# A change to a kernel

A Trainium2 kernel in Tile. Each change is traced through the code before it is run; then its result is given, and at the end why.

## The inputs

From the reference program:

~~~python
D_MODEL = 1024
BATCH = 1
SEQ = 512
DEPTH = 2
DEC_BATCH = 8
DEC_SEQ = 8
PAST_LEN = 1024
PAGE_SIZE = 128
N_MIXERS = 2
N_LRU = (DEPTH + 1) // 2
N_ATT = DEPTH // 2
D_RNN = (3 * D_MODEL) // 2
N_BLOCKS = 16
BLOCK_W = D_RNN // N_BLOCKS
CONV_W = 4
LRU_C = 8.0
N_HEADS = 16
HEAD_DIM = D_MODEL // N_HEADS
D_ATT = N_HEADS * HEAD_DIM
WINDOWS = (128, 512, 2048)
DILATIONS = (1, 4, 16)
N_GROUPS = 3
QKV_W = 3 * N_GROUPS * D_ATT
ATT_SCALE = HEAD_DIM ** -0.5
NEG_INF = -1e30
EPS = 1e-6
kernel_name = "hybrid_rglru_dilated_swa_adaln_step"
_drawn_inputs = setup_inputs
def setup_inputs(seed: int = 0) -> dict:
    key = jax.random.key(seed)
    ks = jax.random.split(key, 32)
    nrm = lambda k, shape, s: jax.random.normal(k, shape, jnp.float32) * s
    buf_lens = [min(w, PAST_LEN) for w in WINDOWS]
    lam = jax.random.uniform(ks[20], (N_LRU, D_RNN), jnp.float32, 0.9, 0.999)
    return {
        "x_prompt": nrm(ks[0], (BATCH, SEQ, D_MODEL), 1.0),
        "x_sample": nrm(ks[1], (DEC_BATCH, DEC_SEQ, D_MODEL), 1.0),
        "state_conv": nrm(ks[2], (N_LRU, DEC_BATCH, CONV_W - 1, D_RNN), 0.5),
        "state_h": nrm(ks[3], (N_LRU, DEC_BATCH, D_RNN), 0.5),
        "cache_kv_g0": nrm(ks[4], (N_ATT, DEC_BATCH, buf_lens[0], 2, N_HEADS, HEAD_DIM), 1.0),
        "cache_kv_g1": nrm(ks[5], (N_ATT, DEC_BATCH, buf_lens[1], 2, N_HEADS, HEAD_DIM), 1.0),
        "cache_kv_g2": nrm(ks[6], (N_ATT, DEC_BATCH, buf_lens[2], 2, N_HEADS, HEAD_DIM), 1.0),
        "c_prompt": nrm(ks[7], (BATCH, D_MODEL), 1.0),
        "c_sample": nrm(ks[8], (DEC_BATCH, D_MODEL), 1.0),
        "norm_g": 1.0 + nrm(ks[9], (DEPTH, D_MODEL), 0.02),
        "ada_w": nrm(ks[10], (DEPTH, D_MODEL, 3 * D_MODEL), 0.3 * D_MODEL ** -0.5),
        "ada_b": nrm(ks[11], (DEPTH, 3 * D_MODEL), 0.02),
        "final_g": 1.0 + nrm(ks[12], (D_MODEL,), 0.02),
        "lru_w_in": nrm(ks[13], (N_LRU, D_MODEL, 2 * D_RNN), D_MODEL ** -0.5),
        "lru_conv_w": nrm(ks[14], (N_LRU, CONV_W, D_RNN), CONV_W ** -0.5),
        "lru_conv_b": nrm(ks[15], (N_LRU, D_RNN), 0.02),
        "lru_wa": nrm(ks[16], (N_LRU, N_BLOCKS, BLOCK_W, BLOCK_W), BLOCK_W ** -0.5),
        "lru_ba": nrm(ks[17], (N_LRU, D_RNN), 0.02),
        "lru_wx": nrm(ks[18], (N_LRU, N_BLOCKS, BLOCK_W, BLOCK_W), BLOCK_W ** -0.5),
        "lru_bx": nrm(ks[19], (N_LRU, D_RNN), 0.02),
        "lru_lambda": jnp.log(lam) - jnp.log1p(-lam),
        "lru_w_out": nrm(ks[21], (N_LRU, D_RNN, D_MODEL), D_RNN ** -0.5),
        "att_w_in": nrm(ks[22], (N_ATT, D_MODEL, QKV_W + D_ATT), D_MODEL ** -0.5),
        "att_w_out": nrm(ks[23], (N_ATT, D_ATT, D_MODEL), D_ATT ** -0.5),
    }
def setup_inputs(seed=0):
    import zlib
    import numpy as np
    out = dict(_drawn_inputs(seed))
    spreads = {}
    factors = {'cache_kv_g0': 3.777,
     'cache_kv_g1': 8.0,
     'cache_kv_g2': 8.0,
     'norm_g': 2.765,
     'final_g': 2.881,
     'lru_ba': 8.0,
     'lru_bx': 8.0}
    for name, (base, spread) in spreads.items():
        noise = np.random.default_rng([zlib.crc32(name.encode()), seed]).standard_normal(out[name].shape)
        drawn = base * np.exp(spread * noise) if base else spread * noise
        out[name] = __import__('jax').numpy.asarray(drawn.astype(out[name].dtype))
    for name, factor in factors.items():
        out[name] = (out[name] * factor).astype(out[name].dtype)
    return out
~~~

## The kernel

This version passes the check below. Parts that the changes do not touch are left out, as marked.

~~~python
from contextlib import ExitStack
import numpy as np
import concourse.bass as bass
import concourse.tile as tile
from concourse import mybir
from concourse._compat import with_exitstack
F32 = mybir.dt.float32
F32R = mybir.dt.float32r
AF = mybir.ActivationFunctionType
ALU = mybir.AluOpType
AX = mybir.AxisListType
PSUM = bass.MemoryType.PSUM
DRAM = bass.MemoryType.DRAM
DM = 1024
NT = 576
NP = 512
CHUNKS = ((0, 256), (256, 576))
DR = 1536
# ... lines 19 to 24 left out
S_OFF = {"g0": 0, "new": 128, "g1": 224, "g2": 736}
S_W = 1248
def shape_consts():
    neg = np.float32(-1e30)
    p = np.arange(128)
    eye = np.eye(128, dtype=np.float32)
# ... lines 31 to 34 left out
    small = np.concatenate([eye, sel], axis=1)
    r, s = p // 32, p % 32
    tabp = np.zeros((128, 1536), np.float32)
    for B in range(4):
        tq = (128 * B + 4 * s + r)[:, None]
        k0 = []
        for b in ([B - 1, B] if B else [B]):
            k0.append(128 * b + p)
        tk0 = np.concatenate(k0)[None, :]
# ... lines 44 to 54 left out
    same, tn = (c32 // 8) == b4, c32 % 8
# ... lines 56 to 65 left out
    return np.ascontiguousarray(small), np.ascontiguousarray(tab)
@with_exitstack
def kernel_body(
    ctx: ExitStack,
    tc: tile.TileContext,
    x_prompt, x_sample, state_conv, state_h, cache0, cache1, cache2,
    c_prompt, c_sample, norm_g, ada_w, ada_b, final_g,
    lru_w_in, lru_conv_w, lru_conv_b, lru_wa, lru_ba, lru_wx, lru_bx, lru_lambda, lru_w_out,
    att_w_in, att_w_out, c_small, c_tab,
    y_prompt, y_sample, p_conv, p_h, p_kv0, p_kv1, p_kv2, s_conv, s_h, s_kv0, s_kv1, s_kv2,
):
    nc = tc.nc
    V, S, G, T = nc.vector, nc.scalar, nc.gpsimd, nc.tensor
    base = ctx.enter_context(tc.tile_pool(name="base", bufs=1))
    wp = ctx.enter_context(tc.tile_pool(name="wp", bufs=2))
    ps = ctx.enter_context(tc.tile_pool(name="ps", bufs=1, space=PSUM))
    dram = ctx.enter_context(tc.tile_pool(name="dram", bufs=1, space=DRAM))
    def bank(tag, bufs, name):
        return ps.tile([128, 512], F32, name=name, tag=tag, bufs=bufs)
    mm_bank = lambda: bank("mm", 3, "mm")
    tp_bank = lambda: bank("tp", 2, "tp")
# ... lines 87 to 157 stand in the diff
        t = pool.tile([128, n], F32, name="nt")
        V.tensor_scalar(v, ms, 1.0 / DM, EPS, ALU.mult, ALU.add)
        S.activation(y, v, AF.Sqrt)
        V.reciprocal(y, y)
        V.tensor_tensor(t, y, y, ALU.mult)
# ... lines 163 to 255 stand in the diff
    l2 = lp.tile([128, 12], F32, name="l2")
    V.tensor_scalar(la, lamT, -1.0, None, ALU.mult)
    V.tensor_tensor(lz, la, lamT, ALU.max)
    S.activation(lz, lz, AF.Exp, scale=-1.0)
    V.tensor_scalar(lw, lz, 2.0, None, ALU.add)
    V.reciprocal(lw, lw)
    V.tensor_tensor(lw, lw, lz, ALU.mult)
    V.tensor_tensor(l2, lw, lw, ALU.mult)
    V.tensor_scalar(lz, l2, 1.0 / 19.0, None, ALU.mult)
    for n in (17, 15, 13, 11, 9, 7, 5, 3):
        V.scalar_tensor_tensor(lz, lz, 1.0 / n, l2, ALU.add, ALU.mult)
# ... lines 267 to 402 stand in the diff
        V.scalar_tensor_tensor(dst[:, cs], pt[:, 0:256], modT[0][:, 16 + m, 0:1], x[:, cs], ALU.mult, ALU.add)
# ... lines 404 to 451 stand in the diff
    nc.scalar.dma_start(tab, c_tab)
    tabp, tabs, hmask = tab[:, 0:1536], tab[:, 1536:2784], tab[:, 2784:3040]
    ysel, slr = tab[:, 3040:3072], tab[:, 3072:3076]
    y = ap.tile([128, 8, NT], F32, name="y")
    QB = ap.tile([128, 3, 2, 8, 32], F32, name="QB")
    G.memset(QB, 0.0)
    PT12 = [ap.tile([128, 4, 2, 128], F32, name=f"PT12{i}") for i in range(2)]
    for t in PT12:
        G.memset(t, 0.0)
    caches = (cache0, cache1, cache2)
    p_kv = (p_kv0, p_kv1, p_kv2)
    s_kv = (s_kv0, s_kv1, s_kv2)
    flip = [0]
    def evac(dst, src):
        flip[0] ^= 1
        if flip[0]:
            S.activation(dst, src, AF.Copy)
        else:
            V.tensor_copy(dst, src)
# ... lines 471 to 483 stand in the diff
        hp = 2 * hq + hpi
        q, k, tok = [], [], []
# ... lines 486 to 492 stand in the diff
                    if c == 0:
                        S.activation(dst[:, cs], pt[:, 0:256], AF.Copy, scale=0.125)
                    else:
                        order = "p (b s r) -> p b r s" if g == 0 else "p (r b s) -> p b r s"
                        evac(dst.rearrange(order, b=4, r=4)[:, 2 * half:2 * half + 2],
                             pt[:, 0:256].rearrange("p (b r s) -> p b r s", b=2, r=4))
                    if half and c == 0:
                        for e in range(2):
                            hl = 2 * hpi + e
                            V.tensor_scalar(QB[64 * e:64 * e + 64, g, hpi, :, 8 * hl:8 * hl + 8],
# ... lines 503 to 509 stand in the diff
                if c == 1:
                    k.append(dst)
                hd = slice(128 * hp, 128 * hp + 128)
                if g == 0:
                    if c == 2:
                        tp = tp_bank()
                        for b in range(4):
                            T.transpose(tp[:, 128 * b:128 * b + 128], dst[:, 128 * b:128 * b + 128], eye)
                        t = t512("tok", 5)
                        evac(t, tp)
                        tok.append(t)
                        kn = t[:, 384:512]
                    else:
                        tp = tp_bank()
                        T.transpose(tp[:, 0:128], dst[:, 384:512], eye)
                        kn = ap.tile([128, 128], F32, name="kn", tag="kn", bufs=2)
                        evac(kn, tp[:, 0:128])
                    nc.gpsimd.dma_start(p_kv0[0, 0].rearrange("t c h d -> t c (h d)")[:, c - 1, hd], kn)
                else:
                    tp = tp_bank()
                    for r in range(4):
                        T.transpose(tp[:, 128 * r:128 * r + 128], dst[:, 128 * r:128 * r + 128], eye)
                    t = t512("tok", 5)
                    evac(t, tp)
# ... lines 534 to 536 left out
                    if c == 2:
                        tok.append(t)
        return q, k, tok
    def prompt_att(hp, q, k, tok):
        PT0 = [ap.tile([128, 896], F32, name="PT0", tag="PT0", bufs=2) for _ in range(2)]
        for B in range(4):
            w0, w1 = (256 if B else 128), 32 * (B + 1)
            W = w0 + 2 * w1
            for hh in range(2):
                rows_ = slice(64 * hh, 64 * hh + 64)
                sc = sc_bank()
                T.matmul(sc[:, 0:w0], q[0][rows_, 128 * B:128 * B + 128],
                         k[0][rows_, 128 * (B + 1) - w0:128 * (B + 1)], start=True, stop=True)
                for g in (1, 2):
                    for r in range(4):
                        T.matmul(sc[32 * r:32 * r + 32, w0 + (g - 1) * w1:w0 + g * w1],
                                 q[g][rows_, 128 * B + 32 * r:128 * B + 32 * r + 32],
                                 k[g][rows_, 128 * r:128 * r + w1], start=True, stop=True, skip_group_check=True)
                p = t512("p", 2)
                nm = ap.tile([128, 3], F32, name="nm", tag="nm", bufs=4)
                V.scalar_tensor_tensor(p[:, 0:W], tabp[:, WOFF[B]:WOFF[B] + W], SLOPES[2 * hp + hh], sc[:, 0:W],
                                       ALU.mult, ALU.add)
                V.tensor_reduce(nm[:, 0:1], p[:, 0:W], axis=AX.X, op=ALU.max, negate=True)
                S.activation(p[:, 0:W], p[:, 0:W], AF.Exp, bias=nm[:, 0:1], accum_out=nm[:, 1:2])
                V.reciprocal(nm[:, 2:3], nm[:, 1:2])
                V.tensor_scalar(p[:, 0:W], p[:, 0:W], nm[:, 2:3], None, ALU.mult)
                tp = tp_bank()
                for i in range(w0 // 128):
                    T.transpose(tp[:, 128 * i:128 * i + 128], p[:, 128 * i:128 * i + 128], eye)
                for g in (1, 2):
                    T.transpose(tp[0:w1, 128 + 128 * g:256 + 128 * g], p[:, w0 + (g - 1) * w1:w0 + g * w1], eye)
                c0 = 256 * B + 128 - w0 if B else 0
# ... lines 569 to 585 left out
    def kv_new(hq, KVN):
        KVt = ap.tile([96, 2, 2, 256], F32, name="KVt", tag="KVt", bufs=1)
        for kv in range(2):
            tp = tp_bank()
            for bg in range(2):
                for hpi in range(2):
                    c0 = 256 * bg + 128 * hpi
# ... lines 593 to 600 left out
    def load_cache(g, kv, hp, b):
# ... lines 602 to 607 left out
        else:
            src = cache2[0, b, :, kv].rearrange("(s c e) h d -> e s c (h d)", s=64, e=2)
# ... lines 610 to 612 left out
    def sample_att(hq, bg, KVN, KVt):
# ... lines 614 to 655 left out
        S.activation(Sb, Sb, AF.Exp, bias=nm[:, 0:1], accum_out=nm[:, 1:2])
        V.reciprocal(nm[:, 2:3], nm[:, 1:2])
        pT = ap.tile([128, 10, 128], F32, name="pT", tag="pT", bufs=1)
        tp = tp_bank()
        T.transpose(tp[:, 0:128], Sb[:, 0:128], eye)
        T.transpose(tp[0:96, 128:256], Sb[:, 128:224], eye)
        evac(pT[:, 0], tp[:, 0:128])
        evac(pT[0:96, 1], tp[0:96, 128:256])
        for g in (1, 2):
            tp = tp_bank()
            for c in range(4):
                c0 = S_OFF[f"g{g}"] + 128 * c
                T.transpose(tp[:, 128 * c:128 * c + 128], Sb[:, c0:c0 + 128], eye)
            evac(pT[:, 4 * g - 2:4 * g + 2], tp.rearrange("p (c q) -> p c q", c=4))
        pv = pv_bank()
        T.matmul(pv[:, 0:256], pT[0:96, 1], KVt[:, 1, bg], start=True, stop=False, skip_group_check=True)
        for hpi in range(2):
            cs = slice(128 * hpi, 128 * hpi + 128)
            vr = load_cache(0, 1, 2 * hq + hpi, 4 * bg)
            for b in range(4):
                T.matmul(pv[32 * b:32 * b + 32, cs], pT[:, 0, 32 * b:32 * b + 32], vr[:, b],
                         start=False, stop=False, skip_group_check=True)
            for g in (1, 2):
                vr = [load_cache(g, 1, 2 * hq + hpi, 4 * bg + b) for b in range(4)]
                for c in range(4):
                    for b in range(4):
                        T.matmul(pv[32 * b:32 * b + 32, cs], pT[:, 4 * g - 2 + c, 32 * b:32 * b + 32], vr[b][:, c],
                                 start=False, stop=(g == 2 and c == 3 and hpi == 1), skip_group_check=True)
        ym = ap.tile([128, 256], F32, name="ym", tag="ym", bufs=2)
        V.scalar_tensor_tensor(ym, pv[:, 0:256], nm[:, 2:3], hmask, ALU.mult, ALU.mult)
        tp = tp_bank()
        for hpi in range(2):
            T.matmul(tp[:, 32 * hpi:32 * hpi + 32], ym[:, 128 * hpi:128 * hpi + 128], ysel, start=True, stop=True)
        ys = y[:, 2 * hq:2 * hq + 2, NP + 32 * bg:NP + 32 * bg + 32]
# ... lines 690 to 698 left out
    for m in range(8):
        split(y[:, m], hH[:, m], hL[:, m])
    att.close()
    fp = ctx.enter_context(tc.tile_pool(name="fin", bufs=1))
    fg = fp.tile([128, DM], F32, name="fg")
    nc.scalar.dma_start(fg, final_g.rearrange("(o d) -> o d", o=1).broadcast_to([128, DM]))
    yt = fp.tile([128, 5, DM], F32, name="ytok")
    for m in range(8):
        W = load_w(att_w_out[0, :, 128 * m:128 * (m + 1)], 8)
        xr = fp.tile([128, NT], F32, name="xr1", tag="xr1", bufs=2)
        nc.scalar.dma_start(xr, xs_dram[1][:, m])
        yf = fp.tile([128, NT], F32, name="yf", tag="yf", bufs=2)
        def fevac(half, pt):
            dst = yf[:, 256 * half:256 * half + 256].rearrange("p (b s r) -> p b r s", b=2, r=4)
            S.activation(dst, pt[:, 0:256].rearrange("p (b r s) -> p b r s", b=2, r=4), AF.Copy,
                         scale=modT[1][:, 16 + m, 0:1])
# ... lines 715 to 721 stand in the diff
            T.transpose(a[:, 128 * i:128 * i + 128], yf[:, 128 * i:128 * i + 128], eye)
        T.transpose(b[0:64, 0:128], yf[:, NP:], eye)
        evac(yt[:, 0:4, fs], a.rearrange("p (i f) -> p i f", i=4))
        evac(yt[0:64, 4, fs], b[0:64, 0:128])
    fs0 = fp.tile([128, 5], F32, name="fs0")
    fr = fp.tile([128, 5], F32, name="fr")
    V.memset(fs0, 1.0)
    for i in range(5):
        n = 128 if i < 4 else 64
        o = fp.tile([128, DM], F32, name="fo", tag="fo", bufs=3)
        S.activation(o[0:n], yt[0:n, i], AF.Square, accum_out=fs0[0:n, i:i + 1])
    rsqrt(fp, fs0, fr)
    for i in range(5):
        n = 128 if i < 4 else 64
        o = fp.tile([128, DM], F32, name="fo", tag="fo", bufs=3)
        V.scalar_tensor_tensor(o[0:n], yt[0:n, i], fr[0:n, i:i + 1], fg[0:n], ALU.mult, ALU.mult)
# ... lines 738 to 741 left out
_INS = ['x_prompt', 'x_sample', 'state_conv', 'state_h', 'cache_kv_g0', 'cache_kv_g1', 'cache_kv_g2',
        'c_prompt', 'c_sample', 'norm_g', 'ada_w', 'ada_b', 'final_g', 'lru_w_in', 'lru_conv_w', 'lru_conv_b',
        'lru_wa', 'lru_ba', 'lru_wx', 'lru_bx', 'lru_lambda', 'lru_w_out', 'att_w_in', 'att_w_out']
# ... lines 745 to 748 left out
def kernel(**inputs):
# ... lines 750 to 756 left out
    small, tab = shape_consts()
    for name, a in [(n, inputs[n]) for n in _INS] + [("c_small", small), ("c_tab", tab)]:
        a = _np.ascontiguousarray(a)
        arrays[f"in_{name}_dram"] = a
        args.append(nc.dram_tensor(f"in_{name}_dram", a.shape, _mybir.dt.from_np(a.dtype), kind="ExternalInput").ap())
    for i, shape in enumerate(_OUTS):
        args.append(nc.dram_tensor(f"out_{i}_dram", shape, _mybir.dt.float32, kind="ExternalOutput").ap())
# ... lines 764 to 767 left out
~~~

## The check

Each version is built for the chip and then run in the instruction-level simulator with its race detector on. The run must end, and the outputs must be finite and agree with the reference within bounds. A version can fail by a data race, a semaphore race, a deadlock, NaN or inf, wrong values, a read of memory that it has not written, or a refusal by the build. The simulator fills memory that was never written with NaN and refuses most reads of bytes that still belong to an earlier tile. Tile gives a tile its slot at its first write; tiles of one tag take their slots in the order in which the code first writes them, while other ready work may be reordered; a deadlock over slots is found when the kernel is built.

## Change 1, to the kernel above

~~~diff
--- before.py
+++ after.py
@@ -87,71 +87,102 @@
     sc_bank = lambda: bank("sc", 2, "sc")
     pv_bank = lambda: bank("pv", 1, "pv")
     small = base.tile([128, 138], F32, name="small")
-    nc.sync.dma_start(small, c_small)
     eye, sel = small[:, 0:128], small[:, 128:138]
     ones = base.tile([128, 128], F32, name="ones")
-    V.memset(ones, 1.0)
     hH = base.tile([128, 8, NT], F32R, name="hH")
     hL = base.tile([128, 8, NT], F32R, name="hL")
     modT = [base.tile([128, 24, 10], F32, name=f"mod{l}") for l in range(2)]
-    vecT = base.tile([128, 112], F32, name="vecT")
-    adabT = base.tile([128, 48], F32, name="adabT")
-    h0T = base.tile([128, 8, 12], F32, name="h0T")
-    cvT = base.tile([128, 24, 12], F32, name="cvT")
-    cT = base.tile([128, 8, 32], F32, name="cT")
     xs_dram = [dram.tile([128, 8, NT], F32, name=f"xres{l}") for l in range(2)]
+    lsm = ExitStack()
+    lsp = lsm.enter_context(tc.tile_pool(name="lsmall", bufs=1))
+    vecT = lsp.tile([128, 112], F32, name="vecT")
+    adabT = lsp.tile([128, 48], F32, name="adabT")
+    cT = lsp.tile([128, 8, 32], F32, name="cT")
+    h0T = lsp.tile([128, 8, 12], F32, name="h0T")
+    cvT = lsp.tile([128, 24, 12], F32, name="cvT")
     cw = vecT[:, 0:48].rearrange("p (k j) -> p k j", k=4)
     cb, ba, bx, lamT = (vecT[:, 48 + 12 * i:60 + 12 * i] for i in range(4))
     ng = vecT[:, 96:112].rearrange("p (l j) -> p l j", l=2)
+    def smp(ap):
+        return ap.rearrange("p (b t) -> p b t", t=8)
+    def per_batch(col):
+        return col.unsqueeze(2).broadcast_to([128, 8, 8])
     def split(x, H, L):
         S.activation(H, x, AF.Copy)
         V.tensor_tensor(L, x, H.bitcast(F32), ALU.subtract)
-    def load_w(src, kt):
+    def load_raw(src, kt):
         raw = wp.tile([128, 8, 128], F32, name="wraw", tag="wraw", bufs=3)[:, :kt]
         nc.sync.dma_start(raw, src.rearrange("(k p) c -> p k c", p=128))
+        return raw
+    def split_w(raw, kt):
         H = wp.tile([128, 8, 128], F32R, name="wH", tag="wH", bufs=2)[:, :kt]
         L = wp.tile([128, 8, 128], F32R, name="wL", tag="wL", bufs=2)[:, :kt]
         split(raw, H, L)
         return H, L
-    def project(parts, XH, XL, evac):
-        n = sum(k for _, _, k, _ in parts)
+    def load_w(src, kt):
+        return split_w(load_raw(src, kt), kt)
+    def project(parts, evac):
+        n = sum(len(p[2]) for p in parts)
         for half in range(2):
             c0, c1 = CHUNKS[half]
-            cs = slice(c0, c1)
             pt = mm_bank()[:, :c1 - c0]
             i = 0
-            for H, L, kt, k0 in parts:
-                for k in range(kt):
+            for H, L, xs in parts:
+                for k, (XH, XL) in enumerate(xs):
                     for a, b in ((H, XH), (H, XL), (L, XH)):
-                        T.matmul(pt, a[:, k], b[:, k0 + k, cs], start=(i == 0), stop=(i == 3 * n - 1))
+                        T.matmul(pt, a[:, k], b[:, c0:c1], start=(i == 0), stop=(i == 3 * n - 1))
                         i += 1
             evac(half, pt)
-    def load_rows(pool, src, n, name):
-        t = pool.tile([128, 128], F32, name=name)
-        nc.scalar.dma_start(t[0:n], src)
-        return t
-    def ada_part(pool, l, ch):
-        pt = sc_bank()
-        for q in range(4):
-            w = wp.tile([128, 8, 128], F32, name="adaw", tag="wraw", bufs=3).rearrange("p (k a) c -> p k (a c)", k=2)
-            nc.sync.dma_start(
-                w, ada_w[l, 256 * q:256 * (q + 1), 512 * ch:512 * (ch + 1)].rearrange("(k p) c -> p k c", p=128))
-            for k in range(2):
-                kt = 2 * q + k
-                j = kt % 4
-                T.matmul(pt[32 * j:32 * j + 32], cT[:, kt], w[:, k], start=(q < 2), stop=(q >= 2))
+    def project_wide(ws, xs, evacs):
+        pts = []
+        for o in range(3):
+            a = mm_bank()
+            b = sc_bank() if o < 2 else pv_bank()
+            pts.append((a[:, 0:256], b[:, 0:320]))
+        n = len(xs)
+        for k, (XH, XL) in enumerate(xs):
+            for o, (H, L) in enumerate(ws):
+                for half in range(2):
+                    c0, c1 = CHUNKS[half]
+                    for i, (a, b) in enumerate(((H, XH), (H, XL), (L, XH))):
+                        T.matmul(pts[o][half], a[:, k], b[:, c0:c1], start=(k == 0 and i == 0),
+                                 stop=(k == n - 1 and i == 2))
+        for o in range(3):
+            for half in range(2):
+                evacs[o](half, pts[o][half])
+    hX = [(hH[:, k], hL[:, k]) for k in range(8)]
+    def ada_mod(pool, l, pt, f0, f1):
         part = pool.tile([128, 512], F32, name="adap", tag="adap", bufs=1)
         V.tensor_copy(part, pt)
         mt = tp_bank()[:, 0:40].rearrange("p (f c) -> p f c", c=10)
         for f in range(4):
             T.matmul(mt[:, f], part[:, 128 * f:128 * (f + 1)], sel, start=True, stop=True)
-        fs = slice(4 * ch, 4 * ch + 4)
-        bias = adabT[:, 24 * l + 4 * ch:24 * l + 4 * ch + 4]
-        V.tensor_tensor(modT[l][:, fs], mt, bias.unsqueeze(2).broadcast_to([128, 4, 10]), ALU.add)
-        if ch in (2, 3):
-            g = ng[:, l, 4 * (ch - 2):4 * (ch - 2) + 4]
-            V.scalar_tensor_tensor(modT[l][:, fs], modT[l][:, fs], 1.0,
-                                   g.unsqueeze(2).broadcast_to([128, 4, 10]), ALU.add, ALU.mult)
+        for i, f in ((0, f0), (2, f1)):
+            bias = adabT[:, 24 * l + f:24 * l + f + 2].unsqueeze(2).broadcast_to([128, 2, 10])
+            V.tensor_tensor(modT[l][:, f:f + 2], mt[:, i:i + 2], bias, ALU.add)
+            if 8 <= f < 16:
+                g = ng[:, l, f - 8:f - 6].unsqueeze(2).broadcast_to([128, 2, 10])
+                V.scalar_tensor_tensor(modT[l][:, f:f + 2], modT[l][:, f:f + 2], 1.0, g, ALU.add, ALU.mult)
+    def ada_cols(l, f0, f1, k0, k1):
+        w = ada_w[l, 128 * k0:128 * k1].rearrange("(k p) c -> p k c", p=128)
+        if f1 == f0 + 2:
+            return [(slice(0, 4), w[:, :, 128 * f0:128 * f0 + 512])]
+        return [(slice(0, 2), w[:, :, 128 * f0:128 * f0 + 256]), (slice(2, 4), w[:, :, 128 * f1:128 * f1 + 256])]
+    def ada_part(pool, l, f0, f1, wpool=None, kstep=2):
+        pt = sc_bank()
+        for k0 in range(0, 8, kstep):
+            if wpool is None:
+                w = wp.tile([128, 8, 128], F32, name="adaw", tag="wraw", bufs=3).rearrange(
+                    "p (k a) c -> p k a c", k=2)
+            else:
+                w = wpool.tile([128, kstep, 4, 128], F32, name="adaw", tag="adaw", bufs=4)
+            for fs, src in ada_cols(l, f0, f1, k0, k0 + kstep):
+                nc.sync.dma_start(w[:, :, fs].rearrange("p k a c -> p k (a c)"), src)
+            for k in range(kstep):
+                j = (k0 + k) % 4
+                T.matmul(pt[32 * j:32 * j + 32], cT[:, k0 + k], w[:, k].rearrange("p a c -> p (a c)"),
+                         start=(k0 + k < 4), stop=(k0 + k >= 4))
+        ada_mod(pool, l, pt, f0, f1)
     def rsqrt(pool, ms, y):
         n = ms.shape[-1]
         v = pool.tile([128, n], F32, name="nv")
@@ -163,93 +194,108 @@
         V.tensor_tensor(t, t, v, ALU.mult)
         V.tensor_scalar(t, t, -0.5, 1.5, ALU.mult, ALU.add)
         V.tensor_tensor(y, y, t, ALU.mult)
-    def modulate(pool, l, kt, xn):
-        h = pool.tile([128, NT], F32, name="hmod", tag="hmod", bufs=2)
+    def token_bcast(pool, rs):
+        bcp, bcs = tp_bank(), tp_bank()
+        for i in range(5):
+            n = 128 if i < 4 else 64
+            dg = pool.tile([128, 128], F32, name="dg", tag="dg", bufs=2)
+            V.tensor_scalar(dg[0:n, 0:n], eye[0:n, 0:n], rs[0:n, i:i + 1], None, ALU.mult)
+            dst = bcp[:, 128 * i:128 * (i + 1)] if i < 4 else bcs[:, 0:64]
+            T.matmul(dst, ones[0:n], dg[0:n, 0:n], start=True, stop=True)
+        return bcp, bcs[:, 0:64]
+    def modulate(h, l, kt, xn):
         A, Bv = modT[l][:, 8 + kt], modT[l][:, kt]
         V.tensor_scalar(h[:, 0:NP], xn[:, 0:NP], A[:, 0:1], Bv[:, 0:1], ALU.mult, ALU.add)
-        hs = h[:, NP:].rearrange("p (b t) -> p b t", t=8)
-        V.tensor_tensor(hs, xn[:, NP:].rearrange("p (b t) -> p b t", t=8),
-                        A[:, 1:9].unsqueeze(2).broadcast_to([128, 8, 8]), ALU.mult)
-        V.tensor_tensor(hs, hs, Bv[:, 1:9].unsqueeze(2).broadcast_to([128, 8, 8]), ALU.add)
+        hs = smp(h[:, NP:])
+        V.tensor_tensor(hs, smp(xn[:, NP:]), per_batch(A[:, 1:9]), ALU.mult)
+        V.tensor_tensor(hs, hs, per_batch(Bv[:, 1:9]), ALU.add)
         split(h, hH[:, kt], hL[:, kt])
     start = ExitStack()
     sp = start.enter_context(tc.tile_pool(name="start", bufs=1))
     c_sb = sp.tile([16, DM], F32, name="c_sb")
-    nc.scalar.dma_start(c_sb[0:1], c_prompt)
-    nc.scalar.dma_start(c_sb[1:9], c_sample)
+    nc.sync.dma_start(c_sb[0:1], c_prompt)
+    nc.sync.dma_start(c_sb[1:9], c_sample)
+    nc.sync.dma_start(small, c_small)
+    xin = sp.tile([128, 5, DM], F32, name="xin")
+    for i in range(4):
+        nc.scalar.dma_start(xin[:, i], x_prompt[0, 128 * i:128 * (i + 1)])
+    nc.scalar.dma_start(xin[0:64, 4], x_sample.rearrange("b t d -> (b t) d"))
+    V.memset(ones, 1.0)
+    V.memset(cT, 0.0)
     csg = sp.tile([16, DM], F32, name="csg")
     S.activation(csg[0:9], c_sb[0:9], AF.Sigmoid)
     V.tensor_tensor(csg[0:9], csg[0:9], c_sb[0:9], ALU.mult)
-    V.memset(cT, 0.0)
     ct = tp_bank()
     for k in range(8):
         T.transpose(ct[:, 16 * k:16 * k + 9], csg[0:9, 128 * k:128 * (k + 1)], eye[0:9, 0:9])
     V.tensor_copy(cT[:, :, 0:9], ct[:, 0:128].rearrange("p (k c) -> p k c", c=16)[:, :, 0:9])
     rows = sp.tile([128, 128], F32, name="rows")
-    nc.scalar.dma_start(rows[0:48], lru_conv_w[0].rearrange("k (j p) -> (k j) p", p=128))
+    nc.gpsimd.dma_start(rows[0:48], lru_conv_w[0].rearrange("k (j p) -> (k j) p", p=128))
     for i, v in enumerate((lru_conv_b, lru_ba, lru_bx, lru_lambda)):
-        nc.scalar.dma_start(rows[48 + 12 * i:60 + 12 * i], v[0].rearrange("(j p) -> j p", p=128))
-    nc.scalar.dma_start(rows[96:112], norm_g.rearrange("l (j p) -> (l j) p", p=128))
-    abr = load_rows(sp, ada_b.rearrange("l (j p) -> (l j) p", p=128), 48, "abr")
+        nc.gpsimd.dma_start(rows[48 + 12 * i:60 + 12 * i], v[0].rearrange("(j p) -> j p", p=128))
+    nc.gpsimd.dma_start(rows[96:112], norm_g.rearrange("l (j p) -> (l j) p", p=128))
+    abr = sp.tile([48, 128], F32, name="abr")
+    nc.gpsimd.dma_start(abr, ada_b.rearrange("l (j p) -> (l j) p", p=128))
+    hrow = [sp.tile([96, 128], F32, name=f"hrow{i}") for i in range(4)]
+    srows = state_conv[0].rearrange("b k (j p) -> (b k j) p", p=128)
+    nc.gpsimd.dma_start(hrow[0], state_h[0].rearrange("b (j p) -> (b j) p", p=128))
+    for i in range(3):
+        nc.gpsimd.dma_start(hrow[1 + i], srows[96 * i:96 * (i + 1)])
     vt = tp_bank()
     T.transpose(vt[:, 0:112], rows[0:112], eye[0:112, 0:112])
-    T.transpose(vt[:, 128:176], abr[0:48], eye[0:48, 0:48])
+    T.transpose(vt[:, 128:176], abr, eye[0:48, 0:48])
     V.tensor_copy(vecT, vt[:, 0:112])
     V.tensor_copy(adabT, vt[:, 128:176])
-    hrow = load_rows(sp, state_h[0].rearrange("b (j p) -> (b j) p", p=128), 96, "hrow")
-    srows = state_conv[0].rearrange("b k (j p) -> (b k j) p", p=128)
-    crow = [load_rows(sp, srows[96 * i:96 * (i + 1)], 96, f"crow{i}") for i in range(3)]
-    st = tp_bank()
-    for i, rw in enumerate([hrow] + crow):
-        T.transpose(st[:, 96 * i:96 * (i + 1)], rw[0:96], eye[0:96, 0:96])
-    V.tensor_copy(h0T, st[:, 0:96].rearrange("p (b j) -> p b j", j=12))
-    V.tensor_copy(cvT, st[:, 96:384].rearrange("p (b j) -> p b j", j=12))
-    xin = sp.tile([128, 5, DM], F32, name="xin")
-    nc.scalar.dma_start(xin[:, 0:4], x_prompt[0].rearrange("(i p) d -> p i d", p=128))
-    nc.scalar.dma_start(xin[0:64, 4], x_sample.rearrange("b t d -> (b t) d"))
-    xn = sp.tile([128, 5, DM], F32, name="xn")
+    xT = sp.tile([128, 8, NT], F32, name="xT")
+    xsq = sp.tile([128, DM], F32, name="xsq")
     ssum = sp.tile([128, 5], F32, name="ssum")
     rstd = sp.tile([128, 5], F32, name="rstd")
     V.memset(ssum, 1.0)
     for i in range(5):
         n = 128 if i < 4 else 64
-        S.activation(xn[0:n, i], xin[0:n, i], AF.Square, accum_out=ssum[0:n, i:i + 1])
-    rsqrt(sp, ssum, rstd)
+        S.activation(xsq[0:n], xin[0:n, i], AF.Square, accum_out=ssum[0:n, i:i + 1])
     for i in range(5):
         n = 128 if i < 4 else 64
-        V.tensor_scalar(xn[0:n, i], xin[0:n, i], rstd[0:n, i:i + 1], None, ALU.mult)
-    xnT = sp.tile([128, 8, NT], F32, name="xnT")
+        for kq in range(2):
+            a = mm_bank()
+            for k in range(4):
+                kt = 4 * kq + k
+                T.transpose(a[:, 128 * k:128 * k + n], xin[0:n, i, 128 * kt:128 * (kt + 1)], eye[0:n, 0:n])
+            dst = xT[:, 4 * kq:4 * kq + 4, 128 * i:128 * i + n]
+            src = a.rearrange("p (k c) -> p k c", k=4)[:, :, 0:n]
+            if kq:
+                S.activation(dst, src, AF.Copy)
+            else:
+                V.tensor_copy(dst, src)
+    rsqrt(sp, ssum, rstd)
+    nc.scalar.dma_start(xs_dram[0], xT)
+    bcp, bcs = token_bcast(sp, rstd)
+    xn = sp.tile([128, 8, NT], F32, name="xn")
     for kt in range(8):
-        fs = slice(128 * kt, 128 * (kt + 1))
-        xt = sp.tile([128, NT], F32, name="xt", tag="xt", bufs=2)
-        for src, dst, e in ((xn, xnT[:, kt], 0), (xin, xt, 1)):
-            a, b = tp_bank(), pv_bank()
-            for i in range(4):
-                T.transpose(a[:, 128 * i:128 * (i + 1)], src[:, i, fs], eye)
-            T.transpose(b[:, 0:64], src[0:64, 4, fs], eye[0:64, 0:64])
-            if e:
-                S.activation(dst[:, 0:NP], a, AF.Copy)
-            else:
-                V.tensor_copy(dst[:, 0:NP], a)
-            V.tensor_copy(dst[:, NP:], b[:, 0:64])
-        nc.scalar.dma_start(xs_dram[0][:, kt], xt)
-    for ch in range(4):
-        ada_part(sp, 0, ch)
-    for kt in range(8):
-        modulate(sp, 0, kt, xnT[:, kt])
+        V.tensor_tensor(xn[:, kt, 0:NP], xT[:, kt, 0:NP], bcp, ALU.mult)
+        V.tensor_tensor(xn[:, kt, NP:], xT[:, kt, NP:], bcs, ALU.mult)
+    raw0 = []
+    for c in range(4):
+        ada_part(sp, 0, 2 * c, 8 + 2 * c, sp, 4)
+        if c == 0:
+            raw0 = [load_raw(lru_w_in[0, :, 128 * j:128 * (j + 1)], 8) for j in range(3)]
+        for kt in (2 * c, 2 * c + 1):
+            h = sp.tile([128, NT], F32, name="hmod", tag="hmod", bufs=2)
+            modulate(h, 0, kt, xn[:, kt])
+    st = tp_bank()
+    for i, rw in enumerate(hrow):
+        T.transpose(st[:, 96 * i:96 * (i + 1)], rw, eye[0:96, 0:96])
+    V.tensor_copy(h0T, st[:, 0:96].rearrange("p (b j) -> p b j", j=12))
+    V.tensor_copy(cvT, st[:, 96:384].rearrange("p (b j) -> p b j", j=12))
     start.close()
     lru = ExitStack()
     lp = lru.enter_context(tc.tile_pool(name="lru", bufs=1))
-    yH = lp.tile([128, 12, NT], F32R, name="yH")
-    yL = lp.tile([128, 12, NT], F32R, name="yL")
+    def grp(tag, bufs, dt=F32):
+        return lp.tile([128, 3, NT], dt, name=tag, tag=tag, bufs=bufs)
     stT = lp.tile([128, 12, 36], F32, name="stT")
-    lwork = ExitStack()
-    lp = lwork.enter_context(tc.tile_pool(name="lwork", bufs=1))
-    nsp = lp.tile([128, 12], F32, name="nsp")
     csp = lp.tile([128, 12], F32, name="csp")
-    graw = [lp.tile([128, 896], F32, name=f"graw{i}") for i in range(2)]
-    for g in graw:
-        G.memset(g, 0.0)
+    graw = lp.tile([128, 896], F32, name="graw")
+    G.memset(graw, 0.0)
     la = lp.tile([128, 12], F32, name="la")
     lz = lp.tile([128, 12], F32, name="lz")
     lw = lp.tile([128, 12], F32, name="lw")
@@ -267,136 +313,134 @@
     V.scalar_tensor_tensor(lz, lz, 1.0, lw, ALU.add, ALU.mult)
     V.tensor_scalar(la, la, 0.0, None, ALU.max)
     V.scalar_tensor_tensor(la, lz, 2.0, la, ALU.mult, ALU.add)
-    V.tensor_scalar(nsp, la, -8.0, None, ALU.mult)
     V.tensor_scalar(csp, la, 8.0, None, ALU.mult)
-    def smp(ap):
-        return ap.rearrange("p (b t) -> p b t", t=8)
-    def lt(name, bufs, dt=F32):
-        return lp.tile([128, NT], dt, name=name, tag=name, bufs=bufs)
-    def xb_tile(j):
-        H, L = load_w(lru_w_in[0, :, 128 * j:128 * (j + 1)], 8)
-        xp = lp.tile([128, 603], F32, name="xpad", tag="xpad", bufs=2)
-        xps = xp[:, 515:603].rearrange("p (b t) -> p b t", t=11)
-        V.memset(xp[:, 0:3], 0.0)
-        V.tensor_copy(xps[:, :, 0:3], cvT[:, :, j].rearrange("p (b k) -> p b k", k=3))
-        def evac(half, pt):
-            if half == 0:
-                S.activation(xp[:, 3:259], pt, AF.Copy)
-            else:
-                S.activation(xp[:, 259:515], pt[:, 0:256], AF.Copy)
-                V.tensor_copy(xps[:, :, 3:], smp(pt[:, 256:]))
-        project([(H, L, 8, 0)], hH, hL, evac)
-        G.tensor_copy(stT[:, j, 0:3], xp[:, 512:515])
-        G.tensor_copy(stT[:, j, 4:28].rearrange("p (b k) -> p b k", k=3), xps[:, :, 8:11])
-        xc = lt("xc", 3)
-        for k in range(4):
-            for dst, src in ((xc[:, 0:NP], xp[:, k:k + NP]), (smp(xc[:, NP:]), xps[:, :, k:k + 8])):
-                if k == 0:
-                    V.tensor_scalar(dst, src, cw[:, 0, j:j + 1], cb[:, j:j + 1], ALU.mult, ALU.add)
+    def xb_group(g, raws=None):
+        xp = [lp.tile([128, 603], F32, name="xpad", tag="xpad", bufs=3) for _ in range(3)]
+        xps = [t[:, 515:603].rearrange("p (b t) -> p b t", t=11) for t in xp]
+        def make(o):
+            def evac(half, pt):
+                if half == 0:
+                    S.activation(xp[o][:, 3:259], pt, AF.Copy)
                 else:
-                    V.scalar_tensor_tensor(dst, src, cw[:, k, j:j + 1], dst, ALU.mult, ALU.add)
-        xH, xL = lt("xcH", 3, F32R), lt("xcL", 3, F32R)
-        split(xc, xH, xL)
+                    S.activation(xp[o][:, 259:515], pt[:, 0:256], AF.Copy)
+                    V.tensor_copy(xps[o][:, :, 3:], smp(pt[:, 256:]))
+            return evac
+        xc = grp("XC", 2)
+        xH, xL = grp("XH", 1, F32R), grp("XL", 1, F32R)
+        def conv(o):
+            j = 3 * g + o
+            G.tensor_copy(stT[:, j, 0:3], xp[o][:, 512:515])
+            G.tensor_copy(stT[:, j, 4:28].rearrange("p (b k) -> p b k", k=3), xps[o][:, :, 8:11])
+            for k in range(4):
+                for dst, src in ((xc[:, o, 0:NP], xp[o][:, k:k + NP]), (smp(xc[:, o, NP:]), xps[o][:, :, k:k + 8])):
+                    if k == 0:
+                        V.tensor_scalar(dst, src, cw[:, 0, j:j + 1], cb[:, j:j + 1], ALU.mult, ALU.add)
+                    else:
+                        V.scalar_tensor_tensor(dst, src, cw[:, k, j:j + 1], dst, ALU.mult, ALU.add)
+            split(xc[:, o], xH[:, o], xL[:, o])
+        for o in range(3):
+            V.memset(xp[o][:, 0:3], 0.0)
+            V.tensor_copy(xps[o][:, :, 0:3], cvT[:, :, 3 * g + o].rearrange("p (b k) -> p b k", k=3))
+        if raws:
+            project_wide([split_w(r, 8) for r in raws], hX, [make(o) for o in range(3)])
+            for o in range(3):
+                conv(o)
+        else:
+            for o in range(3):
+                j = 3 * g + o
+                project([load_w(lru_w_in[0, :, 128 * j:128 * (j + 1)], 8) + (hX,)], make(o))
+                conv(o)
         return xc, xH, xL
     PIECES = {(0, 0): 0, (0, 1): 1, (1, 0): 2, (1, 1): 3, (1, 2): 4, (2, 1): 5, (2, 2): 6}
     RUNS = ((0, 0, 96, 0, 0), (1, 0, 32, 96, 96), (1, 32, 96, 0, 352), (2, 0, 64, 64, 448),
             (2, 64, 96, 0, 704), (3, 0, 96, 32, 800))
-    def gate_w(i, w, g):
+    def gate_w(w, g):
         for blk, r0, r1, p0, col in RUNS:
-            nc.sync.dma_start(graw[i][p0:p0 + r1 - r0, col:col + 96], w[0, 4 * g + blk, r0:r1])
+            nc.sync.dma_start(graw[p0:p0 + r1 - r0, col:col + 96], w[0, 4 * g + blk, r0:r1])
         H = lp.tile([128, 7, 128], F32R, name="gH", tag="gH", bufs=2)
         L = lp.tile([128, 7, 128], F32R, name="gL", tag="gL", bufs=2)
-        split(graw[i].rearrange("p (k c) -> p k c", c=128), H, L)
+        split(graw.rearrange("p (k c) -> p k c", c=128), H, L)
         return H, L
     def gates(g, xs):
-        ws = [gate_w(0, lru_wa, g), gate_w(1, lru_wx, g)]
-        ut, at, mt = [], [], []
+        xc, xH, xL = xs
+        R, IG, A, M = grp("R", 1), grp("IG", 1), grp("A", 1), grp("M", 2)
+        ws = [gate_w(lru_wa, g), gate_w(lru_wx, g)]
         for o in range(3):
             j = 3 * g + o
             ins = [a for a in range(3) if (a, o) in PIECES]
-            res = [lt("rg", 3), lt("ig", 3)]
-            for (H, L), dst, bias in zip(ws, res, (ba, bx)):
+            for (H, L), dst, bias in zip(ws, (R, IG), (ba, bx)):
                 for half in range(2):
                     c0, c1 = CHUNKS[half]
-                    cs = slice(c0, c1)
                     pt = sc_bank()[:, :c1 - c0]
                     n = 0
                     for a in ins:
                         pc = PIECES[(a, o)]
-                        for w, x in ((H, xs[a][1]), (H, xs[a][2]), (L, xs[a][1])):
-                            T.matmul(pt, w[:, pc], x[:, cs], start=(n == 0), stop=(n == 3 * len(ins) - 1))
+                        for w, x in ((H, xH), (H, xL), (L, xH)):
+                            T.matmul(pt, w[:, pc], x[:, a, c0:c1], start=(n == 0), stop=(n == 3 * len(ins) - 1))
                             n += 1
-                    S.activation(dst[:, cs], pt, AF.Sigmoid, bias=bias[:, j:j + 1])
-            r, ig = res
-            G.tensor_tensor(ig, ig, xs[o][0], ALU.mult)
-            ut.append((r, ig))
+                    S.activation(dst[:, o, c0:c1], pt, AF.Sigmoid, bias=bias[:, j:j + 1])
+            V.tensor_scalar(R[:, o], R[:, o], csp[:, j:j + 1], None, ALU.mult)
+            G.tensor_tensor(IG[:, o], IG[:, o], xc[:, o], ALU.mult)
+        S.activation(A, R, AF.Exp, scale=-1.0)
+        S.activation(R, R, AF.Tanh)
+        G.tensor_tensor(M, A, A, ALU.mult)
+        V.scalar_tensor_tensor(R, M, 1.0, R, ALU.add, ALU.mult)
+        S.activation(R, R, AF.Sqrt)
+        V.tensor_tensor(IG, R, IG, ALU.mult)
+        first = lambda t: t[:, :, NP:].rearrange("p o (b t) -> p o b t", t=8)[:, :, :, 0]
+        tmp = lp.tile([128, 3, 8], F32, name="htmp", tag="htmp", bufs=1)
+        V.tensor_tensor(tmp, first(A), h0T[:, :, 3 * g:3 * g + 3].rearrange("p b o -> p o b"), ALU.mult)
+        V.tensor_tensor(first(IG), first(IG), tmp, ALU.add)
+        V.memset(first(A), 0.0)
         for o in range(3):
             j = 3 * g + o
-            r, ig = ut[o]
-            a = lt("at", 3)
-            S.activation(a, r, AF.Exp, scale=nsp[:, j:j + 1])
-            S.activation(r, r, AF.Tanh, scale=csp[:, j:j + 1])
-            m = lt("mt", 1)
-            G.tensor_tensor(m, a, a, ALU.mult)
-            V.scalar_tensor_tensor(r, m, 1.0, r, ALU.add, ALU.mult)
-            at.append(a)
-        hs = []
-        for o in range(3):
-            S.activation(ut[o][0], ut[o][0], AF.Sqrt)
+            V.tensor_tensor_scan(M[:, o], A[:, o], IG[:, o], 0.0, ALU.mult, ALU.add)
+            G.tensor_copy(stT[:, j, 3:4], M[:, o, NP - 1:NP])
+            G.tensor_copy(stT[:, j, 28:36], smp(M[:, o, NP:])[:, :, 7])
+        return M
+    def gb_group(g, hs):
+        last = g == 3
+        YH = grp("XH", 1, F32R) if last else grp("YH", 3, F32R)
+        YL = grp("XL", 1, F32R) if last else grp("YL", 3, F32R)
         for o in range(3):
             j = 3 * g + o
-            r, ig = ut[o]
-            a = at[o]
-            V.tensor_tensor(ig, r, ig, ALU.mult)
-            first = lambda t: smp(t[:, NP:])[:, :, 0]
-            tmp = lp.tile([128, 8], F32, name="htmp", tag="htmp", bufs=2)
-            V.tensor_tensor(tmp, first(a), h0T[:, :, j], ALU.mult)
-            V.tensor_tensor(first(ig), first(ig), tmp, ALU.add)
-            V.memset(first(a), 0.0)
-            h = lt("hs", 3)
-            V.tensor_tensor_scan(h, a, ig, 0.0, ALU.mult, ALU.add)
-            G.tensor_copy(stT[:, j, 3:4], h[:, NP - 1:NP])
-            G.tensor_copy(stT[:, j, 28:36], smp(h[:, NP:])[:, :, 7])
-            hs.append(h)
-        return hs
-    def gb_tile(j, h):
-        H, L = load_w(lru_w_in[0, :, DR + 128 * j:DR + 128 * (j + 1)], 8)
-        yt = lt("yt", 1)
-        def evac(half, pt):
-            cs = slice(*CHUNKS[half])
-            sg = lp.tile([128, 320], F32, name="sg", tag="sg", bufs=1)[:, :cs.stop - cs.start]
-            S.activation(sg, pt, AF.Sigmoid)
-            V.tensor_tensor(yt[:, cs], pt, sg, ALU.mult)
-            G.tensor_tensor(yt[:, cs], yt[:, cs], h[:, cs], ALU.mult)
-        project([(H, L, 8, 0)], hH, hL, evac)
-        split(yt, yH[:, j], yL[:, j])
-    xs = [xb_tile(o) for o in range(3)]
-    for ch in (4, 5):
-        ada_part(lp, 0, ch)
-    for g in range(4):
-        hs = gates(g, xs)
-        if g < 3:
-            xs = [xb_tile(3 * g + 3 + o) for o in range(3)]
-        for o in range(3):
-            gb_tile(3 * g + o, hs[o])
-        if g < 3:
-            for ch in (2 * g, 2 * g + 1):
-                ada_part(lp, 1, ch)
-    lwork.close()
-    nrm = ExitStack()
-    x1p = nrm.enter_context(tc.tile_pool(name="x1", bufs=1))
-    so = [tp_bank(), tp_bank(), sc_bank()]
-    sto = x1p.tile([64, DR], F32, name="sto")
-    for i in range(3):
-        for o in range(4):
-            T.transpose(so[i][0:36, 128 * o:128 * (o + 1)], stT[:, 4 * i + o], eye)
-        V.tensor_copy(sto[0:36, 512 * i:512 * (i + 1)], so[i][0:36])
-    nc.scalar.dma_start(p_conv[0, 0], sto[0:3])
-    nc.scalar.dma_start(p_h[0], sto[3:4])
-    nc.scalar.dma_start(s_conv[0].rearrange("b k d -> (b k) d"), sto[4:28])
-    nc.scalar.dma_start(s_h[0], sto[28:36])
+            yt = lp.tile([128, NT], F32, name="yt", tag="yt", bufs=1)
+            def evac(half, pt):
+                cs = slice(*CHUNKS[half])
+                sg = lp.tile([128, 320], F32, name="sg", tag="sg", bufs=1)[:, :cs.stop - cs.start]
+                S.activation(sg, pt, AF.Sigmoid)
+                V.tensor_tensor(yt[:, cs], pt, sg, ALU.mult)
+                G.tensor_tensor(yt[:, cs], yt[:, cs], hs[:, o, cs], ALU.mult)
+            project([load_w(lru_w_in[0, :, DR + 128 * j:DR + 128 * (j + 1)], 8) + (hX,)], evac)
+            split(yt, YH[:, o], YL[:, o])
+        return [(YH[:, o], YL[:, o]) for o in range(3)]
+    adas = [(0, 16, 18), (0, 20, 22)] + [(1, 2 * c, 8 + 2 * c) for c in range(4)] + [(1, 16, 18), (1, 20, 22)]
+    def next_ada(n=1):
+        for _ in range(n):
+            if adas:
+                ada_part(lp, *adas.pop(0))
+    yX = []
+    x0 = xb_group(0, raw0)
+    x1g = xb_group(1)
+    m0 = gates(0, x0)
+    next_ada()
+    x2 = xb_group(2)
+    m1 = gates(1, x1g)
+    next_ada()
+    yX += gb_group(0, m0)
+    next_ada()
+    x3 = xb_group(3)
+    m2 = gates(2, x2)
+    next_ada()
+    yX += gb_group(1, m1)
+    next_ada()
+    m3 = gates(3, x3)
+    next_ada()
+    yX += gb_group(2, m2)
+    next_ada(2)
+    yX += gb_group(3, m3)
     def gate_sample(l, m, dst, pt):
-        V.tensor_tensor(smp(dst), smp(pt), modT[l][:, 16 + m, 1:9].unsqueeze(2).broadcast_to([128, 8, 8]), ALU.mult)
+        V.tensor_tensor(smp(dst), smp(pt), per_batch(modT[l][:, 16 + m, 1:9]), ALU.mult)
     def residual0(m, half, pt, x, dst):
         c0 = CHUNKS[half][0]
         cs = slice(c0, c0 + 256)
@@ -404,48 +448,61 @@
         if half:
             gate_sample(0, m, dst[:, NP:], pt[:, 256:])
             V.tensor_tensor(dst[:, NP:], dst[:, NP:], x[:, NP:], ALU.add)
-    x1 = x1p.tile([128, 8, NT], F32, name="x1")
-    acc = x1p.tile([128, NT], F32, name="acc")
+    xg = [grp("XC", 2), grp("XC", 2), grp("R", 1)]
+    x1 = [xg[m // 3][:, m % 3] for m in range(8)]
+    sqs = grp("IG", 1)
+    acc = sqs[:, 2]
+    xr = None
     for m in range(8):
         parts = []
         for q in range(2):
-            H, L = load_w(lru_w_out[0, 768 * q:768 * (q + 1), 128 * m:128 * (m + 1)], 6)
-            parts.append((H, L, 6, 6 * q))
-        xr = x1p.tile([128, NT], F32, name="xr", tag="xr", bufs=2)
-        nc.scalar.dma_start(xr, xs_dram[0][:, m])
-        project(parts, yH, yL, lambda half, pt: residual0(m, half, pt, xr, x1[:, m]))
-        nc.scalar.dma_start(xs_dram[1][:, m], x1[:, m])
+            w = load_w(lru_w_out[0, 768 * q:768 * (q + 1), 128 * m:128 * (m + 1)], 6)
+            parts.append(w + (yX[6 * q:6 * q + 6],))
+        if m % 3 == 0:
+            xr = grp("M", 2)
+            n = min(3, 8 - m)
+            nc.scalar.dma_start(xr[:, 0:n], xs_dram[0][:, m:m + n])
+        project(parts, lambda half, pt: residual0(m, half, pt, xr[:, m % 3], x1[m]))
+        nc.scalar.dma_start(xs_dram[1][:, m], x1[m])
         if m == 0:
-            S.activation(acc, x1[:, m], AF.Square)
+            S.activation(acc, x1[m], AF.Square)
         else:
-            sq = x1p.tile([128, NT], F32, name="sq", tag="sq", bufs=2)
-            S.activation(sq, x1[:, m], AF.Square)
-            G.tensor_tensor(acc, acc, sq, ALU.add)
-    rst = x1p.tile([128, 5], F32, name="rst")
+            sq = sqs[:, m % 2]
+            S.activation(sq, x1[m], AF.Square)
+            if m < 7:
+                G.tensor_tensor(acc, acc, sq, ALU.add)
+    sto = grp("A", 1).rearrange("p a b -> p (a b)")
+    for i in range(3):
+        so = tp_bank()
+        for o in range(4):
+            T.transpose(so[0:36, 128 * o:128 * (o + 1)], stT[:, 4 * i + o], eye)
+        S.activation(sto[0:36, 512 * i:512 * (i + 1)], so[0:36], AF.Copy)
+    nc.gpsimd.dma_start(p_conv[0, 0], sto[0:3, 0:DR])
+    nc.gpsimd.dma_start(p_h[0], sto[3:4, 0:DR])
+    nc.gpsimd.dma_start(s_conv[0].rearrange("b k d -> (b k) d"), sto[4:28, 0:DR])
+    nc.gpsimd.dma_start(s_h[0], sto[28:36, 0:DR])
+    rst0 = lp.tile([128, 5], F32, name="rst0")
+    rst = lp.tile([128, 5], F32, name="rst")
+    V.memset(rst0, 1.0)
     sm = tp_bank()
-    rst0 = x1p.tile([128, 5], F32, name="rst0")
-    V.memset(rst0, 1.0)
     for i in range(5):
         n = 128 if i < 4 else 64
-        T.matmul(sm[0:n, 2 * i:2 * i + 2], acc[:, 128 * i:128 * i + n], ones[:, 0:2], start=True, stop=True)
-        V.tensor_copy(rst0[0:n, i:i + 1], sm[0:n, 2 * i:2 * i + 1])
-    rsqrt(x1p, rst0, rst)
-    bcp, bcs = tp_bank(), sc_bank()
-    for i in range(5):
-        n = 128 if i < 4 else 64
-        dg = x1p.tile([128, 128], F32, name="dg", tag="dg", bufs=2)
-        V.tensor_scalar(dg[0:n, 0:n], eye[0:n, 0:n], rst[0:n, i:i + 1], None, ALU.mult)
-        dst = bcp[:, 128 * i:128 * (i + 1)] if i < 4 else bcs[:, 0:64]
-        T.matmul(dst, ones[0:n], dg[0:n, 0:n], start=True, stop=True)
+        for q, t in enumerate((acc, sqs[:, 1])):
+            T.matmul(sm[0:n, 2 * i:2 * i + 2], t[:, 128 * i:128 * i + n], ones[:, 0:2], start=(q == 0), stop=(q == 1))
+    V.tensor_copy(rst0[:, 0:4], sm[:, 0:8].rearrange("p (i c) -> p i c", c=2)[:, :, 0])
+    V.tensor_copy(rst0[0:64, 4:5], sm[0:64, 8:9])
+    rsqrt(lp, rst0, rst)
+    bcp, bcs = token_bcast(lp, rst)
+    nat = lambda ap: ap.rearrange("p (b s r) -> p b r s", b=4, r=4)
     for kt in range(8):
-        xn1 = x1p.tile([128, NT], F32, name="xn1", tag="xn1", bufs=2)
-        nat = lambda ap: ap.rearrange("p (b s r) -> p b r s", b=4, r=4)
-        V.tensor_tensor(xn1[:, 0:NP].rearrange("p (b r s) -> p b r s", b=4, r=4), nat(x1[:, kt, 0:NP]), nat(bcp),
+        tm = grp("M", 2)
+        xn1, h = tm[:, 0], tm[:, 1]
+        V.tensor_tensor(xn1[:, 0:NP].rearrange("p (b r s) -> p b r s", b=4, r=4), nat(x1[kt][:, 0:NP]), nat(bcp),
                         ALU.mult)
-        V.tensor_tensor(xn1[:, NP:], x1[:, kt, NP:], bcs[:, 0:64], ALU.mult)
-        modulate(x1p, 1, kt, xn1)
-    nrm.close()
+        V.tensor_tensor(xn1[:, NP:], x1[kt][:, NP:], bcs, ALU.mult)
+        modulate(h, 1, kt, xn1)
     lru.close()
+    lsm.close()
     att = ExitStack()
     ap = att.enter_context(tc.tile_pool(name="att", bufs=1))
     tab = ap.tile([128, 3076], F32, name="tab")
@@ -471,13 +528,13 @@
     def t512(name, bufs):
         return ap.tile([128, 512], F32, name=name, tag=name, bufs=bufs)
     for m in range(8):
-        H, L = load_w(att_w_in[0, :, 9216 + 128 * m:9216 + 128 * (m + 1)], 8)
+        W = load_w(att_w_in[0, :, 9216 + 128 * m:9216 + 128 * (m + 1)], 8)
         def gate_evac(half, pt):
             cs = slice(*CHUNKS[half])
             sg = ap.tile([128, 320], F32, name="asg", tag="asg", bufs=1)[:, :cs.stop - cs.start]
             S.activation(sg, pt, AF.Sigmoid)
             V.tensor_tensor(y[:, m, cs], pt, sg, ALU.mult)
-        project([(H, L, 8, 0)], hH, hL, gate_evac)
+        project([W + (hX,)], gate_evac)
     def res_view(ap_):
         return ap_.rearrange("p (b r s) -> p b r s", b=4, r=4)
     def qkv(hq, hpi, KVN):
@@ -486,7 +543,7 @@
         for g in range(3):
             for c in range(3):
                 col = 3072 * g + 1024 * c + 128 * hp
-                H, L = load_w(att_w_in[0, :, col:col + 128], 8)
+                W = load_w(att_w_in[0, :, col:col + 128], 8)
                 dst = t512("vT", 2) if c == 2 else t512("qk", 9)
                 def pevac(half, pt):
                     cs = slice(256 * half, 256 * half + 256)
@@ -503,7 +560,7 @@
                                             smp(pt[64 * e:64 * e + 64, 256:]), 0.125, None, ALU.mult)
                     elif half:
                         V.tensor_copy(KVN[:, c - 1, hpi, :, g], pt[:, 256:].rearrange("p (a b) -> p a b", a=2))
-                project([(H, L, 8, 0)], hH, hL, pevac)
+                project([W + (hX,)], pevac)
                 if c == 0:
                     q.append(dst)
                     continue
@@ -715,7 +772,7 @@
             if half:
                 gate_sample(1, m, yf[:, NP:], pt[:, 256:])
                 V.tensor_tensor(yf, yf, xr, ALU.add)
-        project([W + (8, 0)], hH, hL, fevac)
+        project([W + (hX,)], fevac)
         fs = slice(128 * m, 128 * m + 128)
         a, b = tp_bank(), sc_bank()
         for i in range(4):
~~~

### Trace

**1. Inventory, in diff order.**
- Pools: `vecT`, `adabT`, `cT`, `h0T`, `cvT` move from `base` to `lsmall`. The `small` DMA and the `ones` memset move later.
- `load_w` is split into `load_raw` and `split_w`. `project` takes lists of (H, L) views. `project_wide` is new and uses banks mm x3, sc x2, pv x1.
- Ada work uses pairs `f0`, `f1`, with tags `wraw` or `adaw`.
- `token_bcast` is new (tp x2, `dg`). Start transposes x first and then scales.
- LRU moves to `grp` tags XC 2, XH 1, XL 1, R 1, IG 1, A 1, M 2, YH 3, YL 3. There is one `graw`, and the group order changes.
- Tail: `x1`, `sqs`, `xr`, `sto` and `tm` reuse those tags. The norm sum is two accumulated matmuls.
- Attention: call forms only.

**2. Moved initialisation.** `eye` is first read by the `ct` transposes, and `nc.sync.dma_start(small, c_small)` is written above them. `ones` is first read in `token_bcast`, after `V.memset(ones, 1.0)`. `V.memset(cT, 0.0)` precedes the copy into columns 0:9, so columns 9:32 are zero. `abr` and the four `hrow` tiles are filled whole (48 and 96 rows) and transposed with matching `eye` slices. Nothing is read before it is written.

**3. Start phase.** For i=0, each bank takes four 128-column transposes. For i=4, n=64, columns 128k to 128k+64 are written and `[:, :, 0:n]` reads exactly those, into `xT[..., 512:576]`. All 576 tokens of all eight k are written before the `xs_dram[0]` DMA. In `token_bcast`, i=0..3 fill 512 columns of `bcp` and i=4 fills 64 of `bcs`. Both tp slots are held until the `xn` products end, and those products need no tp bank, so `ada_mod` merely waits. Each product has one PSUM input, which VectorE allows.

**4. Ada columns.** c=0 gives (0, 8): `mt[0:2]` goes to 0,1 and `mt[2:4]` to 8,9. c=3 gives (6, 14). The scale test `8 <= f < 16` reads `ng` from f-8, so 14 reads 6:8. Pairs (16,18) and (20,22) take one 512-column slice. Modulating kt 2c and 2c+1 needs just those entries. `adas` has 8 items; the calls are six single ones plus `next_ada(2)`, which makes 8, so all of `modT` is written.

PSUM: k0+k=0..3 start in quadrants 0..3 and 4..7 accumulate there. By the Trainium skill's PSUM page, `first_mm` clears bits only for the bank in the quadrants written, so the four open groups do not spoil each other.

**5. Three weights, two slots.** `[split_w(r, 8) for r in raws]` makes three `wH` with `bufs=2`. Does `ws[2]` wait for `ws[0]`, whose last reader (k=7) is written after the k=0, o=2 matmul? Yes, in written order. However, the o=0 matmuls write `pts[0]`, in banks separate from `pts[2]`, and depend on nothing from `ws[2]`. They are ready work and may go ahead; after k=7 for o=0 the slot is free. `ws[2]` is also the next `wH` in tag order, and the three mm banks are first written as 0,1,2. Strict issue in program order would lock here, but the stated reordering opens it. All three `wraw` slots hold `raw0`; the `start` ada parts use `adaw` in their own pool, so they need no `wraw`.

**6. XH with one slot.** `x1g = xb_group(1)` stands before `gates(0, x0)`, the last reader of the first XH. The second XH split must therefore wait for the gates(0) matmuls. Do those need anything from group 1's splits? They read x0's XH and XL, gH and gL, and sc banks; gH comes from `graw`. None depends on the blocked split. Group 1's own projections use mm banks and `xpad`, and `xpad` is released by the convolutions, not by the split. XC has two slots for x0 and x1g.

Middle trip: x2's XC needs gates(0) finished, and its XH needs gates(1), which waits for neither. gates(2)'s M needs `m0` released by `gb_group(0)`, which is independent. Last: `gb_group(3)` takes XH after gates(3) has read x3. No cycle remains, given the same reordering.

**7. Gate arithmetic.** R is multiplied by 8·softplus, then A=exp(-R) and R=tanh(R); this equals the former scales `nsp` and `csp`. M=A² is consumed by the R product before the scan overwrites M. `first(A)` and `first(IG)` are [128,3,8], and the `h0T` slice rearranged to `p o b` matches. The decay is zeroed after `tmp` has read it. `graw` zeros outside RUNS survive because both weights write the same pieces.

**8. Tail.** `yX` has 12 entries; q=0 takes 0..5 and q=1 takes 6..11. `xr` loads 3, 3 and 2 tiles at m=0, 3, 6. `x1[7]` is `xg[2][:, 1]`; R is free after gates(3).

Squares: m=0 fills acc, m=1..6 are added through slots 1,0,1,0,1,0, and m=7 stays in `sqs[:, 1]`. The two matmuls sum acc and slot 1, so no tile is lost or counted twice. A later i starting in the same bank clears bits, but earlier pairs are complete. `rst0[:, 0:4]` reads full 128-row results and column 4 reads 64 rows. A [128,1728] `sto` covers 1536 columns, and rows 0:36 are written before the DMAs.

**9. Space, in bytes, padded to 32.**
- base: 576+512+36864+1920=39872. wp: 28672. lsmall: 3200. Together 71744.
- lru: 15x6912=103680; stT 1728; csp 64; graw 3584; four small tiles 256; xpad 7296; gH/gL 14336; htmp 96; yt 2304; sg 1280; adap 2048; rst pair 64; nv/nt 64; dg 1024. Sum 137824.
- Total 209568, against about 208 KiB by the Trainium skill's SBUF page. It fits by about 3,200.

Start is about 185 KB. PSUM tags are 3+2+2+1=8 banks.

**10. Scopes and names.** `lru.close()` then `lsm.close()` is stack order. Attention uses `modT`, `small` and `smp`, all still live. `load_rows` has no printed caller left; left-out lines cannot be judged. `hX` views name all eight k of `hH` and `hL`, refilled before each use.

**11. Weighing.** No printed line gives a wrong index, an unwritten read or an illegal operand. The riskiest places are the third `wH` in `project_wide` and the single XH slot across `xb_group(1)` and `gates(0, x0)`. The first is closed by `pts[o][half]` lying in separate banks, which leaves the o=0 matmuls ready; the second by the gates(0) matmuls reading `xH`, `xL` of x0 and nothing from the blocked split. The tight SBUF total follows as a risk. The forecast is a pass, with a slot deadlock at build as the main alternative.

Verdict before the run: it passes the check (chance of passing: 75 in 100).

### Result

The version passed the check.

## Why change 1 passed

A near version deadlocked:

~~~text
DeadlockException: Deadlock detected!
Tile adaw_1719 (needed by I-1720, InstDMACopy from kernel.py::181) is waiting for a slot of tag 'wraw' of pool 'wp' (bufs=3); all of that tag's slots are held by adaw_1710, adaw_1713, adaw_1716.
If the tiles on a line above must be live at the same time, raise bufs= for their tag or give some of them another tag.
  line 831, in kernel: with _tile.TileContext(nc) as tc:
~~~

From that version to this one:

~~~diff
--- before.py
+++ after.py
@@ -171,5 +171,4 @@
     def ada_part(pool, l, f0, f1, wpool=None, kstep=2):
         pt = sc_bank()
-        ws = []
         for k0 in range(0, 8, kstep):
             if wpool is None:
@@ -180,17 +179,8 @@
             for fs, src in ada_cols(l, f0, f1, k0, k0 + kstep):
                 nc.sync.dma_start(w[:, :, fs].rearrange("p k a c -> p k (a c)"), src)
-            ws.append(w)
-            if f1 == f0 + 2:
-                for k in range(kstep):
-                    j = (k0 + k) % 4
-                    T.matmul(pt[32 * j:32 * j + 32], cT[:, k0 + k], w[:, k].rearrange("p a c -> p (a c)"),
-                             start=(k0 + k < 4), stop=(k0 + k >= 4))
-        if f1 != f0 + 2:
-            for a in range(2):
-                for kt in range(8):
-                    j = kt % 4
-                    T.matmul(pt[32 * j:32 * j + 32, 256 * a:256 * a + 256], cT[:, kt],
-                             ws[kt // kstep][:, kt % kstep, 2 * a:2 * a + 2].rearrange("p a c -> p (a c)"),
-                             start=(kt < 4), stop=(kt >= 4), skip_group_check=True)
+            for k in range(kstep):
+                j = (k0 + k) % 4
+                T.matmul(pt[32 * j:32 * j + 32], cT[:, k0 + k], w[:, k].rearrange("p a c -> p (a c)"),
+                         start=(k0 + k < 4), stop=(k0 + k >= 4))
         ada_mod(pool, l, pt, f0, f1)
     def rsqrt(pool, ms, y):
~~~

The easiest place to break is slot life in `ada_part`. With the default `kstep=2`, one call writes four `adaw` tiles under tag `wraw`, which has `bufs=3`. In this version `for k in range(kstep)` stands inside the `k0` loop. Both matmuls that read a tile are thus written before the next tile. The fourth DMA waits only for matmuls on the first tile, and those need nothing from the fourth.

The near version appended every tile to `ws` and, when `f1 != f0 + 2`, issued the matmuls after all four loads. Its first tile was read again at `a=1`, kt 0 and 1. Those reads were written behind the `a=0`, kt 6 and 7 matmuls, which read the fourth tile. The message matches: adaw_1719 waits while adaw_1710, adaw_1713 and adaw_1716 hold all three slots. The `a=1` matmuls write the same PSUM bank as the `a=0` ones, and likely kept their written order, which closes the cycle. The message names the tiles, not the matmuls.

The start-phase calls use `kstep=4` and their own `adaw` tag with `bufs=4`: two tiles per call, so either form fits there. The deciding rule, that a slot is freed only after its tile's last reader, comes from the tile framework and the message. The simulator pass says nothing about the chip.

The trace in hindsight. The recounts agree: 8 `adas` items against 8 taken, 209568 bytes against about 208 KiB, 8 PSUM banks. Steps 5 and 6 carried the forecast. Both leaned on reordering of ready work; the result settles that the third `wH` in `project_wide` and the single XH slot do not deadlock. The trace had a gap: step 4 checked the columns and PSUM quadrants of `ada_part`, and step 5 looked at `wraw` only for `raw0` and the start phase. The four `adaw` tiles over three `wraw` slots in each `next_ada` item were not walked, though that is where the near version locked, in an item with `f1 != f0 + 2`. The call on `load_rows` rested on printed lines only.

To carry over. When a loop loads more tiles of a tag than its `bufs`, check that each tile's last reader is written before the load that needs its slot, or, as with the third `wH` in `project_wide`, can run ahead without that load; a second pass over the kept tiles into the same PSUM bank can close a cycle.
